# A change to a kernel

A Trainium2 kernel in raw Bass. Each change is traced through the code before it is run; then its result is given, and at the end why.

## The inputs

From the reference program:

~~~python
D_MODEL = 1024
BATCH = 1
SEQ = 2048
DEPTH = 2
DEC_BATCH = 8
DEC_SEQ = 1
PAST_LEN = 2048
PAGE_SIZE = 128
D_MIX = D_MODEL
A_HEADS = 8
A_KV_HEADS = 2
A_HEAD_DIM = 64
A_GROUP = A_HEADS // A_KV_HEADS
A_WIDTH = A_HEADS * A_HEAD_DIM
KV_WIDTH = A_KV_HEADS * A_HEAD_DIM
WINDOW = 128
BLOCK = 128
ROPE_THETA = 10000.0
B_WIDTH = D_MIX // 4
B_HEAD_DIM = 64
B_HEADS = B_WIDTH // B_HEAD_DIM
DECAY_LORA = 32
AAA_LORA = 32
B_SHIFT = 3 * B_WIDTH + DECAY_LORA + AAA_LORA
LNX_EPS = 1e-5 * 8 ** 2
C_WIDTH = D_MIX - A_WIDTH - B_WIDTH
C_BLOCKS = 4
C_BLOCK_DIM = C_WIDTH // C_BLOCKS
CONV_W = 4
LRU_C = 8.0
EPS = 1e-6
IN_SIZES = (A_WIDTH, KV_WIDTH, KV_WIDTH, A_WIDTH, B_SHIFT, B_WIDTH, C_WIDTH, C_WIDTH)
P_IN = sum(IN_SIZES)
IN_OFFSETS = tuple(int(o) for o in np.cumsum(IN_SIZES)[:-1])
B_OFFSETS = (B_WIDTH, 2 * B_WIDTH, 3 * B_WIDTH, 3 * B_WIDTH + DECAY_LORA)
kernel_name = "hymba_swa_rwkv7_rglru_step"
~~~

The reference program's inputs, by name, type and shape:

~~~text
x_prompt: float32 [1, 2048, 1024]
x_sample: float32 [8, 1, 1024]
c_prompt: float32 [1, 1024]
c_sample: float32 [8, 1024]
cache_swa_k: float32 [2, 8, 128, 2, 64]
cache_swa_v: float32 [2, 8, 128, 2, 64]
state_rwkv_shift: float32 [2, 8, 832]
state_rwkv_wkv: float32 [2, 8, 4, 64, 64]
state_lru_conv: float32 [2, 8, 3, 256]
state_lru_h: float32 [2, 8, 256]
norm_pre: float32 [2, 1024]
norm_post: float32 [2, 1024]
w_mod: float32 [2, 1024, 3072]
b_mod: float32 [2, 3072]
w_in: float32 [2, 1024, 2880]
w_out: float32 [2, 1024, 1024]
attn_sinks: float32 [2, 8]
rwkv_mu: float32 [2, 832]
rwkv_w0: float32 [2, 256]
rwkv_w_up: float32 [2, 32, 256]
rwkv_a0: float32 [2, 256]
rwkv_a_up: float32 [2, 32, 256]
rwkv_k_k: float32 [2, 256]
rwkv_k_a: float32 [2, 256]
rwkv_r_k: float32 [2, 4, 64]
rwkv_lnx_w: float32 [2, 256]
rwkv_lnx_b: float32 [2, 256]
lru_conv_w: float32 [2, 4, 256]
lru_conv_b: float32 [2, 256]
lru_gate_a_w: float32 [2, 4, 64, 64]
lru_gate_a_b: float32 [2, 256]
lru_gate_x_w: float32 [2, 4, 64, 64]
lru_gate_x_b: float32 [2, 256]
lru_lambda: float32 [2, 256]
~~~

## The kernel

This version passes the check below. Parts that the changes do not touch are left out, as marked.

~~~python
from contextlib import ExitStack
import numpy as np
import concourse.bass as bass
from concourse import mybir
ALU = mybir.AluOpType
ACT = mybir.ActivationFunctionType
F32 = mybir.dt.float32
BF16 = mybir.dt.bfloat16
AX_X = mybir.AxisListType.X
P = 128
D = 1024
KC = D // P
SEQ = 2048
NT = SEQ // P
# ... lines 15 to 35 left out
C_R, C_K, C_V, C_WA, C_KA, C_Q, C_XC, C_VA, C_GB, C_GC, C_GA = (
# ... lines 37 to 51 left out
def DONE(n):
    return n + 2
def BEFORE(n):
    return n + 1
# ... lines 56 to 60 left out
    def start(self, n):
        self.k, self.base = 0, n * self.per
# ... lines 63 to 68 left out
def over(ap, axis, count):
    v = ap.unsqueeze(axis)
    shape = list(v.shape)
# ... lines 72 to 78 stand in the diff
 gbc_mm gbc_out ga_mm ga_copied ga_out
 rope_ready qT_mm qT_ready kT_ready
 s0_mm s1_mm neg0 neg1 es0 es1 exp0 exp1 pT0_mm pT1_mm pT0_act pT0_dve pT1_act pT1_dve pv_mm yA_tm yAT_mm yA_ready window_moved
 y_mm y_sums y_root yn_ready ynT_mm yB_ready ytm_ready
# ... lines 83 to 89 stand in the diff
POOL_SEMS = "x_root y_root o_root".split()
DVE_SEMS = [k for k in TILE_SEMS + list(TILE_STEPS) if k not in PE_SEMS + ACT_SEMS + POOL_SEMS]
PE_STEPS = """ssq_mm proj_mm perm_mm lora_mm kk_mm lru_mm bonus_mm sa_mm vb_mm sr_mm s_mm mean_mm var_mm pt_mm pv_mm o_mm
 ossq_mm""".split()
ACT_STEPS = """root silu tw sig w kknorm gates lru_exps lru_root exp yroot oroot""".split()
DVE_STEPS = """sq ms h proj xs u kksq bonus_in skk vdiag bonus qrows s_new sr y neg ysq lru_t var pd h_new pt ys osq oms""".split()
SAMPLE_SEMS = ("pe", "act", "dve", "x_s", "in_small", "kv_in", "stored")
def AT(step, l):
    steps = next(x for x in (PE_STEPS, ACT_STEPS, DVE_STEPS) if step in x)
    return l * len(steps) + steps.index(step) + 1
DCHUNKS = [(128 * j, 128) for j in range(6)] + [(C_WA, 64), (C_KA, 128)] + [(C_Q + 128 * j, 128) for j in range(4)] + \
    [(C_XC, 128), (C_XC + 128, 128), (C_VA, 128), (C_GB, 128), (C_GB + 128, 128), (C_GC, 128), (C_GC + 128, 128)] + \
    [(C_GA + 128 * j, 128) for j in range(4)]
DGROUPS = ((C_R, 512, (0, 1, 2, 3)), (C_V, 448, (4, 5, 6, 7)), (C_Q, 512, (8, 9, 10, 11)), (C_XC, 384, (12, 13, 14)),
# ... lines 104 to 108 left out
DVE_X = 11
POOL_T = 3
DVE_T, DVE_L, DVE_D = 23, 14, 50
def program(nc, d):
    with ExitStack() as ctx:
        def sb(name, shape, dt=F32):
            return ctx.enter_context(nc.sbuf_tensor(name, shape, dt))
# ... lines 116 to 134 left out
        hT = sb("hT", [P, 2, KC, P])
        stA = sb("stA", [P, 512])
        stB = sb("stB", [P, 512])
        qk = sb("qk", [P, 640])
        rope = sb("rope", [P, 64])
        pB = sb("pB", [P, 7, P + 1])
# ... lines 141 to 159 left out
        Ub = sb("Ub", [P, PAIRS, HD])
# ... lines 161 to 166 stand in the diff
        flag = sb("flag", [P, 1])
        xsT = sb("xsT", [P, KC, B])
# ... lines 169 to 189 left out
        L = {k: sem("l_" + k) for k in (
            "const", "prm", "win", "wout", "wmod0", "wmod1", "wmod2", "wmod3", "wmod4", "wmod5", "mod_mm", "modT_mm", "row_mm", "row_out", "silu_c", "mod_out", "gpc", "gp_mm",
            "gp_out", "sp1", "sp2", "sp3", "cleared", "settled", "padded", "cast", "state", "x_in", "rope_in", "xr_in", "y_out",
            "dve_t", "dve_x", "pool_t", "pool_x", "pool_w", "act_t", "dve_l", "act_l", "zeros", "layer_end", "dve_d")}
# ... lines 194 to 247 left out
        rowbuf = [hT[:, 0, 4 * b:4 * b + 4, :].rearrange("p k t -> p (k t)") for b in range(2)]
        PS = {k: ctx.enter_context(nc.psum_tensor(k, [P, 512], F32))
              for k in ("G0", "G1", "M0", "M1", "M2", "M3", "M4", "M5")}
        G0, G1, M0, M1, M2, M3, M4, M5 = PS["G0"], PS["G1"], PS["M0"], PS["M1"], PS["M2"], PS["M3"], PS["M4"], PS["M5"]
# ... lines 252 to 254 left out
        def _(sp):
            sp.sem_inc(L["y_out"], 16)
            sp.sem_inc(L["state"], 16)
# ... lines 258 to 261 left out
            for l in range(DEPTH):
                src = d["x_prompt"] if l == 0 else d["x_mid"]
# ... lines 264 to 271 stand in the diff
                    sp.wait_ge(s["y_mm"], DONE(n))
                    sp.dma_start(xr, rows(src, i)).then_inc(L["xr_in"], 16)
# ... lines 274 to 289 stand in the diff
                    sp.dma_start(out[l], carry, allow_slow_non_contiguous=out is d["shift_p"]).then_inc(L["state"], 16)
# ... lines 291 to 319 left out
        def _(pe):
            for name in PE_SEMS:
                pe.sem_inc(s[name], TILE_STEPS.get(name, 1))
            mm = nc.tensor.matmul
            def T(out, in_, rows=P):
                return nc.tensor.transpose(out, in_, ident[0:rows, 0:rows])
            def fill(out, H, col, width, ks):
                for k in ks:
                    last = mm(out[:, 0:width], H[:, k, :], Win[:, k, col:col + width], start=k == 0, stop=k == KC - 1)
                return last
            def channels(out, H, col, width):
                for k in range(KC):
                    last = mm(out[0:width, :], Win[:, k, col:col + width], H[:, k, :], start=k == 0, stop=k == KC - 1)
                return last
# ... lines 334 to 338 left out
            with pe.Fori(0, DEPTH) as l:
# ... lines 340 to 359 left out
                for k in range(KC):
                    last = mm((M1 if k < 4 else M2)[:, P * (k % 4):P * (k % 4) + P],
# ... lines 362 to 365 left out
                def x_lo(m):
                    pe.wait_ge(s["xn_ready"], DONE(m))
                    for k in range(4):
                        last = T(G0[:, P * k:P * k + P], xa[:, P * k:P * k + P])
                    last.then_inc(s["xT_lo"], 1)
                def x_hi(m):
                    pe.wait_ge(s["hT_lo"], DONE(m))
                    for k in range(4, 8):
                        last = T(G0[:, P * (k - 4):P * (k - 4) + P], xa[:, P * k:P * k + P])
                    last.then_inc(s["xT_hi"], 1)
                def fill_rk(m, H):
                    pe.wait_ge(s["hT_hi"], DONE(m))
                    pe.wait_ge(s["gbc_out"], BEFORE(m))
# ... lines 379 to 390 stand in the diff
                    T(M1[:, 0:P], xs[:, 4, :])
                    T(M1[:, P:2 * P], xs[:, 5, :]).then_inc(s["vbT_mm"], 1)
                    pe.wait_ge(s["tw_ready"], DONE(m))
                    pe.wait_ge(s["pT1_act"], BEFORE(m))
                    for k in range(4):
                        last = mm(M0[:, P * k:P * k + P], lora[:, P * k:P * k + P], tw[:, :], start=True, stop=True)
                    last.then_inc(s["lora_mm"], 1)
# ... lines 398 to 406 stand in the diff
                    pe.wait_ge(s["rk_out"], DONE(n))
                    fill(G0, H, C_Q, 512, range(0, 6))
# ... lines 409 to 412 left out
                    fill(G0, H, C_Q, 512, range(6, KC)).then_inc(s["q_mm"], 1)
                    pe.wait_ge(s["bonus_in"], DONE(n))
                    pe.wait_ge(s["xv_out"], DONE(n))
                    mm(G1[:, 0:256], ones, bonv[:, :], start=True, stop=True).then_inc(s["bonus_mm"], 1)
                    pe.wait_ge(s["bd_ready"], DONE(n))
                    pe.wait_ge(s["a_ready"], DONE(n))
                    pe.wait_ge(s["vst_ready"], DONE(n))
                    pe.sem_inc(L["settled"], 1)
                    for w, (x, y) in enumerate(((bti, kap), (kap, bti))):
                        for u in range(U):
                            for r, m in zip(half, (M0, M1)):
# ... lines 424 to 427 left out
                    pe.wait_ge(s["o_ready"], BEFORE(n))
                    pe.sem_inc(L["settled"], 1)
# ... lines 430 to 437 left out
                    def squares(level):
                        pe.sem_inc(L["settled"], 1)
# ... lines 440 to 445 left out
                    def multiply(level):
# ... lines 447 to 450 left out
                        pe.sem_inc(L["settled"], 1)
# ... lines 452 to 461 left out
                    pe.sem_inc(L["settled"], 1)
# ... lines 463 to 472 left out
                    fill(G1, H, C_GA, 512, range(2, 4))
                    multiply(2)
                    squares(3)
                    fill(G1, H, C_GA, 512, range(4, 6))
                    pe.wait_ge(s["rope_ready"], DONE(n))
                    pe.wait_ge(s["bt_out"], DONE(n))
                    T(M3[:, 0:P], qk[:, 512:640])
                    for k in range(4):
                        last = T(M4[:, P * k:P * k + P], qk[:, P * k:P * k + P])
# ... lines 482 to 487 stand in the diff
                    def scores(j, ma, mb):
# ... lines 489 to 495 left out
# ... lines 496 to 506 stand in the diff
                                last = T(m[:, P * k:P * k + P], Pm[:, j, k, P * f:P * f + P])
                        return last
                    def values(j):
                        for k in range(4):
                            g = k % 2
                            for f in range(2):
                                last = mm(G1[:, HD * (4 * j + k):HD * (4 * j + k) + HD], PT[:, f, k, :],
                                          Vt[:, f, HD * g:HD * g + HD], start=f == 0, stop=f == 1)
                        return last
                    def right_side(m):
                        prev = S[:, m % 2]
                        pe.sem_inc(L["settled"], 1)
# ... lines 519 to 525 left out
                    def solve(m):
                        pe.wait_ge(s["rh_ready"], STEP(n, m + 1, 2))
                        pe.sem_inc(L["settled"], 1)
# ... lines 529 to 533 left out
                    def next_state(m):
                        prev = S[:, m % 2]
                        pe.wait_ge(s["u_act"], STEP(n, m + 1, 2))
                        pe.sem_inc(L["settled"], 1)
# ... lines 538 to 558 left out
                    def gates(j):
                        return channels(G0[:, P * j:P * j + P], H, C_GB + P * j, P)
                    pe.wait_ge(L["zeros"], l + 1)
# ... lines 562 to 569 stand in the diff
                        pe.wait_ge(s["hT_hi"], DONE(n + 1))
# ... lines 571 to 585 left out
                    probs(1, M0, M1).then_inc(s["pT1_mm"], 1)
# ... lines 587 to 590 left out
                    pe.wait_ge(s["pT1_act"], DONE(n))
                    pe.wait_ge(s["pT1_dve"], DONE(n))
                    values(1).then_inc(s["pv_mm"], 1)
                    if ahead:
                        fill_rk(n + 1, Hn)
                    pe.wait_ge(s["yA_tm"], DONE(n))
                    pe.wait_ge(s["yn_ready"], DONE(n))
                    for k in range(4):
                        last = T(M4[:, P * k:P * k + P], stA[:, P * k:P * k + P])
                    last.then_inc(s["yAT_mm"], 1)
                    for u in range(U):
# ... lines 602 to 608 stand in the diff
                    pe.wait_ge(s["yB_ready"], DONE(n))
                    def project(h, o):
                        for k in range(KC):
                            last = mm(o[:, :], yT[:, k, :], Wout[:, k, 512 * h:512 * h + 512], start=k == 0,
                                      stop=k == KC - 1)
                        return last
                    project(0, M5).then_inc(s["o0_mm"], 1)
                    if ahead:
                        front(n + 1)
                    project(1, M4).then_inc(s["o1_mm"], 1)
                x_lo(l * NT)
# ... lines 620 to 633 stand in the diff
                for k in range(KC):
                    last = mm(M0[:, 0:B], one, dsq[:, k, :], start=k == 0, stop=k == KC - 1)
                last.then_inc(smp["pe"], 1)
                pe.wait_ge(smp["dve"], AT("h", l))
                def proj_channels(g):
                    first, _, chunks = DGROUPS[g]
                    return to_channels(g, MODG + g, M1, B, [(DCHUNKS[j][0] - first, DCHUNKS[j][1], B * j) for j in chunks])
                for g, (col, width, _) in enumerate(DGROUPS):
                    column_groups((G0, G1)[g % 2][:, 0:width], dhp, lambda k: Win[:, k, col:col + width])\
# ... lines 643 to 649 left out
                for k in range(4):
                    last = mm(M0[:, B * k:B * k + B], lora[:, P * k:P * k + P], dtw[0:64, :], start=True, stop=True)
# ... lines 652 to 662 left out
                pe.wait_ge(smp["act"], AT("kknorm", l))
# ... lines 664 to 678 left out
                mm(M0[:, 0:16], ones, dyv[:, :], start=True, stop=True).then_inc(smp["pe"], 1)
                pe.wait_ge(smp["dve"], AT("ysq", l))
                mm(M0[:, 16:32], ones, dq1[:, :], start=True, stop=True).then_inc(smp["pe"], 1)
# ... lines 682 to 684 left out
                T(M5[:, 0:64], Pd[0:64, 0:P], 64).then_inc(smp["pe"], 1)
# ... lines 686 to 703 left out
        def _(act):
            for name in ACT_SEMS:
                act.sem_inc(s[name], TILE_STEPS.get(name, 1))
# ... lines 707 to 710 left out
            A(identb[:, :], ident, ACT.Copy).then_inc(L["cast"], 1)
            A(mkprev[:, :, :], RB[:, 0:256].rearrange("p (a b) -> p a b", a=2), ACT.Copy).then_inc(L["cast"], 1)
            A(mk[:, P:2 * P], RB[:, 256:384], ACT.Copy).then_inc(L["cast"], 1)
            with act.Fori(0, DEPTH) as l:
                act.wait_ge(s["o1_mm"], BEFORE(l * NT))
# ... lines 716 to 732 left out
                act.wait_ge(L["mod_out"], l + 1)
# ... lines 734 to 740 stand in the diff
                    for k in range(4):
                        last = A(H[:, k, :], G0[:, P * k:P * k + P], ACT.Identity, bias=mod[:, k, 0:1],
                                 scale=gs[:, k, 0:1])
                    last.then_inc(s["hT_lo"], 1)
                def copy_rk(m):
# ... lines 746 to 756 stand in the diff
                    A(tw[32:64, :], xs[32:64, 6, :], ACT.Copy).then_inc(s["tw_ready"], 1)
                def decays(m):
                    act.wait_ge(s["lora_mm"], DONE(m))
                    act.wait_ge(s["y_mm"], BEFORE(m))
                    act.wait_ge(s["ynT_mm"], BEFORE(m))
                    for p in range(PAIRS):
                        last = A(sgw[:, P * p:P * p + P], M0[:, P * p:P * p + P], ACT.Sigmoid, bias=par("w0")[:, p:p + 1])
                    last.then_inc(s["sgw_ready"], 1)
                    for p in range(PAIRS):
                        last = A(av[:, P * p:P * p + P], M0[:, 256 + P * p:256 + P * p + P], ACT.Sigmoid,
                                 bias=par("a0")[:, p:p + 1])
                    last.then_inc(s["a_ready"], 1)
                    act.wait_ge(s["kksum_mm"], DONE(m))
                    A(kkv, M2[:, 0:256], ACT.Sqrt).then_inc(s["kknorm"], 1)
                    act.wait_ge(s["cum_ready"], DONE(m))
# ... lines 772 to 778 stand in the diff
                    act.wait_ge(s["window_moved"], BEFORE(n))
                    A(Vt[:, 1, :], G1[:, 256:384], ACT.Copy).then_inc(s["xv_out"], 1)
# ... lines 781 to 786 left out
                    act.wait_ge(s["q_mm"], DONE(n))
                    A(qk[:, 0:512], G0[:, :], ACT.Copy).then_inc(s["q_out"], 1)
                    def power(level):
# ... lines 790 to 795 left out
                        A(NW[half[0], w:], M0[half[0], 256 * w:512].rearrange("p (w u c) -> p w u c", u=U, c=CH),
                          ACT.Copy).then_inc(s["inv_act"], 1)
                    power(1)
                    act.wait_ge(s["btT_mm"], DONE(n))
                    for r, m in zip(half, (M3, M4)):
                        last = A(bkT[r], m[r, :].rearrange("p (w u c) -> p w u c", w=2, c=HD), ACT.Copy)
# ... lines 802 to 813 left out
                    A(kT[:, P:2 * P], M3[:, 0:P], ACT.Copy).then_inc(s["kT_ready"], 1)
                    A(qT[:, :, :], M4[:, :].rearrange("p (c t) -> p c t", c=4), ACT.Copy).then_inc(s["qT_ready"], 1)
                    act.wait_ge(s["lru_t"], DONE(n))
# ... lines 817 to 823 stand in the diff
                    def exps(j, ma, mb, neg, es, done):
# ... lines 825 to 832 left out
                    def solved(m):
                        act.wait_ge(s["u_mm"], STEP(n, m + 1, 2))
                        for r, o in zip(half, HB):
# ... lines 836 to 843 stand in the diff
                    exps(1, M0, M1, s["neg1"], s["es1"], s["exp1"])
                    solved(1)
                    act.wait_ge(s["pT1_mm"], DONE(n))
                    A(PT[:, 0, :, :], M0[:, :].rearrange("p (k q) -> p k q", k=4), ACT.Copy).then_inc(s["pT1_act"], 1)
                    act.wait_ge(s["ga_copied"], DONE(n))
                    A(stB[:, :], stB[:, :], ACT.Silu).then_inc(s["ga_out"], 1)
# ... lines 850 to 861 stand in the diff
                    if ahead:
                        decays(n + 1)
                    act.wait_ge(s["o1_mm"], DONE(n))
# ... lines 865 to 877 stand in the diff
                A(dsg[:, :, :], pj[:, 15:23, :], ACT.Silu).then_inc(smp["act"], 1)
                act.wait_ge(smp["dve"], AT("xs", l))
                A(dtw[0:32, :], dx[0:32, 6, :], ACT.Tanh)
                A(dtw[32:64, :], dx[32:64, 6, :], ACT.Copy).then_inc(smp["act"], 1)
                act.wait_ge(smp["pe"], AT("lora_mm", l))
                for p in range(PAIRS):
                    A(dw[:, p, :], M0[:, B * p:B * p + B], ACT.Sigmoid, bias=par("w0")[:, p:p + 1])
                    last = A(da[:, p, :], M0[:, 16 + B * p:16 + B * p + B], ACT.Sigmoid, bias=par("a0")[:, p:p + 1])
# ... lines 886 to 911 left out
        def _(pool):
            for name in POOL_SEMS:
                pool.sem_inc(s[name], 1)
# ... lines 915 to 920 left out
            with pool.Fori(0, DEPTH) as l:
                def x_root(m):
                    xlink.start(m)
                    pool.wait_ge(s["x_squared"], DONE(m))
                    pool.sem_inc(L["pool_w"], 1)
# ... lines 926 to 939 stand in the diff
                    link(ts(small[:, 5:6], small[:, 5:6], D * EPS, None, ALU.add))
# ... lines 941 to 948 stand in the diff
            for name in DVE_SEMS:
                dve.sem_inc(s[name], TILE_STEPS.get(name, 1))
# ... lines 951 to 958 left out
            ms(pB[:, :, :], 0.0)
# ... lines 960 to 963 left out
            front = Link(dve, L["dve_x"], DVE_X)
            ll = Link(dve, L["dve_l"], DVE_L)
            dl = Link(dve, L["dve_d"], DVE_D)
            dve.sem_inc(L["layer_end"], 1)
            with dve.Fori(0, DEPTH) as l:
# ... lines 969 to 983 left out
                for g in range(MODG):
                    dve.wait_ge(L["mod_mm"], l * 24 + 4 * (g + 1))
                    cp(rowbuf[g % 2], (G0, G1)[g % 2][:, :]).then_inc(L["row_out"], 1)
# ... lines 987 to 1013 left out
# ... lines 1014 to 1020 stand in the diff
                    dve.wait_ge(s["xT_hi"], DONE(m))
                    for k in range(4, 8):
                        last = ts(H[:, k, :], G0[:, P * (k - 4):P * (k - 4) + P], gs[:, k, 0:1], mod[:, k, 0:1],
                                  ALU.mult, ALU.add)
                    last.then_inc(s["hT_hi"], 1)
                xsk = xs[:, 2:4, :].rearrange("p c t -> p (c t)")
                xsr = xs[:, 0:2, :].rearrange("p c t -> p (c t)")
                xsv = xs[:, 4:6, :].rearrange("p c t -> p (c t)")
# ... lines 1029 to 1034 stand in the diff
                    front(tt(xs[0:64, 6, :], pB[0:64, 6, 0:P], pB[0:64, 6, 1:P + 1], ALU.subtract))
                    front(tt(xs[:, :, :], xs[:, :, :], over(par("mu"), 2, P), ALU.mult))
                    tt(xs[:, 0:6, :], xs[:, 0:6, :], pB[:, 0:6, 1:P + 1], ALU.add)
                    tt(xs[0:64, 6, :], xs[0:64, 6, :], pB[0:64, 6, 1:P + 1], ALU.add).then_inc(s["xs_ready"], 1)
                    dve.wait_ge(s["xs_ready"], DONE(m))
                    cp(pB[:, :, 0:1], pB[:, :, P:P + 1]).then_inc(s["carried"], 1)
                    dve.wait_ge(s["y_mm"], BEFORE(m))
                    front(tt(v3(kkr), xs[:, 2:4, :], over(par("kk"), 2, P), ALU.mult))
                    tt(tmp, kkr, kkr, ALU.mult).then_inc(s["sq_ready"], 1)
                def operands(m):
                    dve.wait_ge(s["sgw_ready"], DONE(m))
                    front(nc.vector.tensor_tensor_scan(cum, con("reset"), sgw, 0.0, ALU.mult, ALU.add))
                    tt(cx, cum, sgw, ALU.subtract).then_inc(s["cum_ready"], 1)
                    dve.wait_ge(s["a_ready"], DONE(m))
                    front(stt(v3(kmod), v3(av), -1.0, over(par("ka"), 2, P), ALU.add, ALU.mult))
                    front(stt(kmod, kmod, 1.0, xsk, ALU.add, ALU.mult))
                    dve.wait_ge(s["kknorm"], DONE(m))
                    front(ts(kkv, kkv, 1e-12, None, ALU.max))
                    front(rcp(kkv, kkv))
                    front(tt(kkv, kkr, kkv, ALU.mult))
                    front(tt(av, av, kkv, ALU.mult))
                    front(tt(v3(bonv[:, :]), xs[:, 0:2, :], over(par("rk"), 2, P), ALU.mult))
# ... lines 1057 to 1059 left out
                    tt(bti, v4(av), v4(Em), ALU.mult)
# ... lines 1061 to 1067 stand in the diff
                    mv = M1[:, 0:256].rearrange("p (a h v) -> p a h v", a=PAIRS, h=2)
# ... lines 1069 to 1071 left out
                    last.then_inc(s["vst_ready"], 1)
                    dve.wait_ge(s["xv_out"], DONE(n))
# ... lines 1074 to 1084 left out
                    tt(bonv[:, :], G1[:, 0:256], xsv, ALU.mult).then_inc(s["bonus_out"], 1)
                    dve.wait_ge(s["gA_mm"], DONE(n))
                    o = CST["mst"][0]
                    later = cst[:, o:o + 512]
# ... lines 1089 to 1094 left out
                    dve.wait_ge(s["o_ready"], BEFORE(n))
# ... lines 1096 to 1100 left out
                    def power_T(level):
                        dve.wait_ge(s["inv_mm"], STEP(n, level, 5))
                        if level == 1:
                            dve.wait_ge(s["q_init"], DONE(n))
                        if level > 1:
                            dve.wait_ge(s["q_mm5"], STEP(n, level - 1, 5))
                        w = 0 if level < 5 else 1
                        cp(NW[half[1], w:], M1[half[1], 256 * w:512].rearrange("p (w u c) -> p w u c", u=U, c=CH))\
                            .then_inc(s["inv_dve"], 1)
                    def product(level):
                        dve.wait_ge(s["q_mm5"], STEP(n, level, 5))
                        for r, m in zip(half, HB):
                            last = tt(Q[r, :, :], Q[r, :, :], m[r, 256:512].rearrange("p (u c) -> p u c", c=CH), ALU.add)
                        last.then_inc(s["q_dve"], 1)
                    power_T(1)
                    dve.wait_ge(s["gC_mm"], DONE(n))
                    for r, m in zip(half, HB):
# ... lines 1118 to 1125 stand in the diff
                    tt(r4[:, :, 0, :], q4[:, :, 1, :], over(rope[:, 32:64], 1, 10), ALU.mult)
                    link(tt(r4[:, :, 1, :], q4[:, :, 0, :], over(rope[:, 32:64], 1, 10), ALU.mult))
                    link(tt(qk[:, :].rearrange("p (h f) -> p h f", f=HALF),
# ... lines 1129 to 1136 stand in the diff
                    stt(lth, la2, 1.0, lth, ALU.add, ALU.mult).then_inc(s["lru_t"], 1)
                    product(3)
                    power_T(4)
                    dve.wait_ge(s["lru_root"], DONE(n))
# ... lines 1141 to 1144 left out
                    product(4)
# ... lines 1146 to 1150 left out
                    power_T(5)
                    def maxima(j, ma, mb, ready, neg):
# ... lines 1153 to 1158 left out
                        link(stt(m4, m4, SCALE, sk, ALU.mult, ALU.max))
# ... lines 1160 to 1168 stand in the diff
                            last = ts(RH[r, :, :], o[r, 0:P].rearrange("p (a b) -> p a b", a=2), -1.0, None, ALU.mult)
                        last.then_inc(s["rh_ready"], 1)
                    def state(m, ready, value):
                        dve.wait_ge(ready, value)
                        pend = Ep[:, :].rearrange("p (a t) -> p a t", a=2)[:, :, CH * m + CH - 1:CH * m + CH]
                        for r, o in zip(half, HB):
# ... lines 1175 to 1182 stand in the diff
                    cp(PT[:, 1, :, :], M4[:, :].rearrange("p (k q) -> p k q", k=4)).then_inc(s["pT0_dve"], 1)
# ... lines 1184 to 1186 left out
                    cp(PT[:, 1, :, :], M1[:, :].rearrange("p (k q) -> p k q", k=4)).then_inc(s["pT1_dve"], 1)
# ... lines 1188 to 1205 left out
                    dve.wait_ge(s["pv_mm"], DONE(n))
                    link(tt(stA[:, :].rearrange("p (k v) -> p k v", v=HD), G1[:, :].rearrange("p (k v) -> p k v", v=HD),
# ... lines 1208 to 1211 left out
                    cp(Vt[:, 0, :], Vt[:, 1, :])
# ... lines 1213 to 1218 stand in the diff
                        last = cp(yb[HD * h:HD * h + HD, :].rearrange("p (u t) -> p u t", t=CH),
# ... lines 1220 to 1228 left out
                    if ahead:
# ... lines 1230 to 1237 left out
                x_mean(l * NT)
# ... lines 1239 to 1249 stand in the diff
                    ins.then_inc(smp["dve"], 1)
                    dve.wait_ge(smp["dve"], AT(step, l))
# ... lines 1252 to 1255 left out
                signal(ts(dr1[:, :], M0[:, 0:B], 1.0 / D, EPS, ALU.mult, ALU.add), "ms")
                dve.wait_ge(smp["act"], AT("root", l))
                dl(rcp(dr2[:, :], dr2[:, :]))
                dl(tt(dh[:, :, :], xsT[:, :, :], over(dr2[:, :], 1, KC), ALU.mult))
                dl(tt(dh[:, :, :], dh[:, :, :], gs[:, :, 1:1 + B], ALU.mult))
                signal(tt(dh[:, :, :], dh[:, :, :], mod[:, 0:8, 1:1 + B], ALU.add), "h")
                for g, (_, width, _) in enumerate(DGROUPS):
                    dve.wait_ge(L["row_mm"], l * (ROWS - MODG) + (g + 1))
                    cp(rowbuf[g % 2][:, 0:width], (G0, G1)[g % 2][:, 0:width]).then_inc(L["row_out"], 1)
# ... lines 1265 to 1289 left out
                dve.wait_ge(smp["act"], AT("kknorm", l))
# ... lines 1291 to 1345 left out
                dve.wait_ge(smp["act"], AT("lru_root", l))
# ... lines 1347 to 1364 left out
                dve.wait_ge(smp["pe"], AT("pv_mm", l))
# ... lines 1366 to 1370 left out
                for h in range(2):
                    dve.wait_ge(L["row_mm"], l * (ROWS - MODG) + (len(DGROUPS) + h + 1))
                    cp(rowbuf[h], (G0, G1)[h][:, :]).then_inc(L["row_out"], 1)
# ... lines 1374 to 1386 left out
def _lay_out(inp):
    f = np.float32
    g = {k: np.ascontiguousarray(np.asarray(v)) for k, v in inp.items()}
    def channels(x, n):
        return x.reshape(DEPTH, n, P).transpose(0, 2, 1)
# ... lines 1392 to 1490 left out
~~~

## The check

Each version is built for the chip and then run in the instruction-level simulator with its race detector on. The run must end, and the outputs must be finite and agree with the reference within bounds. A version can fail by a data race, a semaphore race, a deadlock, NaN or inf, wrong values, a read of memory that it has not written, or a refusal by the build. The simulator fills memory that was never written with NaN and refuses most reads of bytes that still belong to an earlier tile. The race detector takes semaphore waits and drains, with what follows from them, as order. Queue order serves between TensorE's matmuls and transposes, except in the row-tile case below; on another engine it does not order a compute instruction's write after an earlier compute instruction's read, whatever the distance. It also counts as data races, when nothing orders them, two engines on one PSUM bank and 32-partition quadrant, reads included; two matmuls from different row tiles of one tiling mode into one bank and quadrant; and two Pool instructions in which different Q7 cores both read or both write the same 16 partitions, the cores being counted from each operand's start partition. A wait on an engine's compute instruction covers its earlier compute instructions. Most reads of SBUF or PSUM bytes last written under another tensor's name are refused, padding included.

## Change 1, to the kernel above

~~~diff
--- before.py
+++ after.py
@@ -72,7 +72,7 @@
     shape[axis] = count
     return v.to_broadcast(shape)
 TILE_SEMS = """x_squared x_root xn_ready xT_lo xT_hi hT_lo hT_hi
- rk_mm vwk_mm rk_out vwk_out pB_ready q_mm q_out xs_ready carried tw_ready lora_mm vbT_mm vst_ready
+ rk_mm wka_mm wka_out waT_mm v_mm rk_out pB_ready q_mm q_out xs_ready carried tw_ready lora_mm vbT_mm vst_ready
  sq_ready kksum_mm sgw_ready a_ready cum_ready exps_ready bonus_in bd_ready bonus_mm bonus_out
  gA_mm gB_mm gC_mm ntn_ready q_init g_ready gC_ready btT_mm bt_out
  xv_mm xv_out conv_ready lru_mm gates_ready lru_exps lru_t lru_root yC_ready kknorm
@@ -83,7 +83,7 @@
  s_mm o0_mm o1_mm o_squared o_root o_ready""".split()
 TILE_STEPS = {"inv_mm": 5, "inv_act": 5, "inv_dve": 5, "q_mm5": 5, "q_dve": 5, "rh_ready": 2, "rh_mm": 2, "u_mm": 2,
               "u_act": 2, "s_ready": 2}
-ACT_SEMS = """kknorm lru_root hT_lo x_squared rk_out vwk_out pB_ready q_out xv_out tw_ready sgw_ready a_ready
+ACT_SEMS = """kknorm lru_root hT_lo x_squared rk_out wka_out pB_ready q_out xv_out tw_ready sgw_ready a_ready
  exps_ready gbc_out inv_act bt_out gates_ready lru_exps qT_ready kT_ready ga_copied ga_out es0 es1 exp0 exp1
  u_act pT0_act pT1_act yA_ready o_squared""".split()
 PE_SEMS = [k for k in TILE_SEMS + list(TILE_STEPS) if k.endswith("_mm") or k in ("xT_lo", "xT_hi", "q_mm5")]
@@ -161,6 +161,7 @@
         S = sb("S", [P, 2, PAIRS, HD])
         bonv = sb("bonv", [P, 256])
         lh = sb("lh", [P, 2, P])
+        wab = sb("wab", [P, 64])
         expo = sb("expo", [P, 1])
         xcb = sb("xcb", [P, 2, P + 3])
         hcar = sb("hcar", [P, 2])
@@ -264,8 +265,9 @@
                 dst = d["y_prompt"] if l == DEPTH - 1 else d["x_mid"]
                 def rows(x, i):
                     return x[bass.ds(i * P, P), :]
-                def load(i, n):
+                def load_x(i):
                     sp.dma_start(xa[:, :], rows(src, i)).then_inc(L["x_in"], 16)
+                def load_rope(i, n):
                     sp.wait_ge(s["rope_ready"], BEFORE(n))
                     sp.dma_start(rope[:, :], d["rope"][i]).then_inc(L["rope_in"], 16)
                 def residual_and_store(i, n):
@@ -274,16 +276,22 @@
                     sp.wait_ge(s["o_ready"], DONE(n))
                     sp.dma_start(rows(dst, i), ob).then_inc(L["y_out"], 16)
                 sp.wait_ge(L["layer_end"], l + 1)
-                load(0, l * NT)
+                load_x(0)
+                load_rope(0, l * NT)
                 if l == 0:
                     sp.wait_ge(L["mod_mm"], 24 - NWM + 1)
                     sp.dma_start(Win[:, :, :], d["w_in"][0]).then_inc(L["win"], 16)
                     sp.dma_start(Wout[:, :, :], d["w_out"][0]).then_inc(L["wout"], 16)
-                with sp.Fori(0, NT - 1) as i:
+                sp.wait_ge(s["xT_hi"], DONE(l * NT))
+                load_x(1)
+                with sp.Fori(0, NT - 2) as i:
                     n = l * NT + i
-                    sp.wait_ge(s["xT_hi"], DONE(n))
-                    load(i + 1, n + 1)
+                    sp.wait_ge(s["xT_hi"], DONE(n + 1))
+                    load_x(i + 2)
+                    load_rope(i + 1, n + 1)
                     residual_and_store(i, n)
+                load_rope(NT - 1, l * NT + NT - 1)
+                residual_and_store(NT - 2, l * NT + NT - 2)
                 residual_and_store(NT - 1, l * NT + NT - 1)
                 for out, carry in ((d["k_p"], kT[:, 0:P]), (d["v_p"], Vt[:, 0, :]), (d["shift_p"], pB[:, :, 0]),
                                    (d["wkv_p"], S[:, 0, :, :]), (d["conv_p"], xcb[:, :, 0:3]), (d["h_p"], hcar[:, :])):
@@ -379,12 +387,17 @@
                     for j in range(4):
                         last = channels(G0[:, P * j:P * j + P], H, C_R + P * j, P)
                     last.then_inc(s["rk_mm"], 1)
-                def fill_vwk(m, H):
+                def fill_wka(m, H):
+                    pe.wait_ge(s["pT1_act"], BEFORE(m))
+                    fill(M0, H, C_WA, 192, range(KC)).then_inc(s["wka_mm"], 1)
+                def fill_v(m, H):
                     pe.wait_ge(s["yA_tm"], BEFORE(m))
-                    for j in range(2):
-                        channels(G1[:, P * j:P * j + P], H, C_V + P * j, P)
-                    channels(G1[:, 2 * P:3 * P], H, C_WA, 64)
-                    fill(G1[:, 3 * P:4 * P], H, C_KA, P, range(KC)).then_inc(s["vwk_mm"], 1)
+                    channels(G1[:, 0:P], H, C_V, P)
+                    pe.wait_ge(s["wka_out"], DONE(m))
+                    pe.wait_ge(s["pT1_dve"], BEFORE(m))
+                    pe.sem_inc(L["settled"], 1)
+                    T(M1[0:64, 256:256 + P], wab[:, :]).then_inc(s["waT_mm"], 1)
+                    channels(G1[:, P:2 * P], H, C_V + P, P).then_inc(s["v_mm"], 1)
                 def front(m):
                     pe.wait_ge(s["xs_ready"], DONE(m))
                     pe.wait_ge(s["pT1_dve"], BEFORE(m))
@@ -398,9 +411,9 @@
                     pe.wait_ge(s["sq_ready"], DONE(m))
                     pe.wait_ge(s["ytm_ready"], BEFORE(m))
                     mm(M2[:, 0:256], ones, tmp, start=True, stop=True).then_inc(s["kksum_mm"], 1)
-                def tile(n, b, ahead):
+                def tile(n, b, ahead, later):
                     H, Hn = hT[:, b], hT[:, 1 - b]
-                    pe.wait_ge(s["vwk_out"], DONE(n))
+                    pe.wait_ge(s["pB_ready"], DONE(n))
                     for j in range(2):
                         channels(G1[:, P * j:P * j + P], H, C_XC + P * j, P)
                     fill(G1[:, 2 * P:3 * P], H, C_VA, P, range(KC)).then_inc(s["xv_mm"], 1)
@@ -482,6 +495,9 @@
                     last.then_inc(s["qT_mm"], 1)
                     multiply(3)
                     squares(4)
+                    if ahead:
+                        pe.wait_ge(s["q_out"], DONE(n))
+                        x_lo(n + 1)
                     fill(G1, H, C_GA, 512, range(6, 8)).then_inc(s["ga_mm"], 1)
                     multiply(4)
                     squares(5)
@@ -496,11 +512,10 @@
                         return last
                     pe.wait_ge(s["qT_ready"], DONE(n))
                     pe.wait_ge(s["kT_ready"], DONE(n))
+                    if ahead:
+                        x_hi(n + 1)
                     scores(0, M3, M4).then_inc(s["s0_mm"], 1)
                     multiply(5)
-                    if ahead:
-                        pe.wait_ge(s["q_out"], DONE(n))
-                        x_lo(n + 1)
                     def probs(j, ma, mb):
                         for f, m in ((0, ma), (1, mb)):
                             for k in range(4):
@@ -562,8 +577,6 @@
                     pe.wait_ge(s["inv_act"], STEP(n, 5, 5))
                     pe.wait_ge(s["inv_dve"], STEP(n, 5, 5))
                     scores(1, M0, M1).then_inc(s["s1_mm"], 1)
-                    if ahead:
-                        x_hi(n + 1)
                     pe.wait_ge(s["q_dve"], STEP(n, 5, 5))
                     right_side(0)
                     if ahead:
@@ -602,7 +615,8 @@
                         last = T(M3[0:HD, P * u:P * u + P], ytm[:, u, :])
                     last.then_inc(s["ynT_mm"], 1)
                     if ahead:
-                        fill_vwk(n + 1, Hn)
+                        fill_wka(n + 1, Hn)
+                        fill_v(n + 1, Hn)
                     pe.wait_ge(s["yC_ready"], DONE(n))
                     pe.wait_ge(s["s_ready"], STEP(n, 2, 2))
                     pe.wait_ge(s["yA_ready"], DONE(n))
@@ -620,14 +634,15 @@
                 x_hi(l * NT)
                 pe.wait_ge(L["win"], (l + 1) * 16)
                 fill_rk(l * NT, hT[:, 0])
-                fill_vwk(l * NT, hT[:, 0])
+                fill_wka(l * NT, hT[:, 0])
+                fill_v(l * NT, hT[:, 0])
                 pe.wait_ge(L["wout"], (l + 1) * 16)
                 front(l * NT)
                 with pe.Fori(0, NT // 2 - 1) as i:
-                    tile(l * NT + 2 * i, 0, True)
-                    tile(l * NT + 2 * i + 1, 1, True)
-                tile(l * NT + NT - 2, 0, True)
-                tile(l * NT + NT - 1, 1, False)
+                    tile(l * NT + 2 * i, 0, True, True)
+                    tile(l * NT + 2 * i + 1, 1, True, True)
+                tile(l * NT + NT - 2, 0, True, False)
+                tile(l * NT + NT - 1, 1, False, False)
                 one = con("reset")[:, 1:2].to_broadcast([P, P])
                 pe.wait_ge(s["o1_mm"], BEFORE((l + 1) * NT))
                 pe.wait_ge(smp["dve"], AT("sq", l))
@@ -734,7 +749,6 @@
                 act.wait_ge(L["zeros"], l + 1)
                 def x_square(m):
                     act.wait_ge(L["x_in"], (m + 1) * 16)
-                    act.wait_ge(s["rope_ready"], BEFORE(m))
                     A(RB[:, :], xa[:, :], ACT.Square, accum_out=small[:, 0:1]).then_inc(s["x_squared"], 1)
                 def h_lo(m, H):
                     act.wait_ge(s["xT_lo"], DONE(m))
@@ -746,11 +760,15 @@
                     act.wait_ge(s["rk_mm"], DONE(m))
                     act.wait_ge(s["carried"], BEFORE(m))
                     A(pB[:, 0:4, 1:P + 1], G0[:, :].rearrange("p (c t) -> p c t", c=4), ACT.Copy).then_inc(s["rk_out"], 1)
-                def copy_vwk(m):
-                    act.wait_ge(s["vwk_mm"], DONE(m))
-                    A(pB[:, 4:6, 1:P + 1], G1[:, 0:256].rearrange("p (c t) -> p c t", c=2), ACT.Copy)
-                    A(pB[0:64, 6, 1:P + 1], G1[0:64, 256:384], ACT.Copy).then_inc(s["pB_ready"], 1)
-                    A(qk[:, 512:640], G1[:, 384:512], ACT.Copy).then_inc(s["vwk_out"], 1)
+                def copy_wka(m):
+                    act.wait_ge(s["wka_mm"], DONE(m))
+                    A(qk[:, 512:640], M0[:, 64:192], ACT.Copy)
+                    A(wab[:, :], M0[:, 0:64], ACT.Copy).then_inc(s["wka_out"], 1)
+                def copy_v(m):
+                    act.wait_ge(s["waT_mm"], DONE(m))
+                    A(pB[0:64, 6, 1:P + 1], M1[0:64, 256:256 + P], ACT.Copy)
+                    act.wait_ge(s["v_mm"], DONE(m))
+                    A(pB[:, 4:6, 1:P + 1], G1[:, 0:256].rearrange("p (c t) -> p c t", c=2), ACT.Copy).then_inc(s["pB_ready"], 1)
                 def low_rank(m):
                     act.wait_ge(s["xs_ready"], DONE(m))
                     A(tw[0:32, :], xs[0:32, 6, :], ACT.Tanh)
@@ -772,7 +790,7 @@
                     A(Em, cum, ACT.Exp, scale=DECAY)
                     A(Ep[:, :], cum, ACT.Exp, scale=-DECAY)
                     A(Ex, cx, ACT.Exp, scale=-DECAY).then_inc(s["exps_ready"], 1)
-                def tile(n, b, ahead):
+                def tile(n, b, ahead, later):
                     act.wait_ge(s["xv_mm"], DONE(n))
                     act.wait_ge(s["conv_ready"], BEFORE(n))
                     A(xcb[:, :, 3:P + 3], G1[:, 0:256].rearrange("p (c t) -> p c t", c=2), ACT.Copy)
@@ -817,7 +835,7 @@
                     A(lth, lth, ACT.Sqrt).then_inc(s["lru_root"], 1)
                     power(4)
                     if ahead:
-                        x_square(n + 1)
+                        h_lo(n + 1, hT[:, 1 - b])
                     act.wait_ge(s["ga_mm"], DONE(n))
                     A(stB[:, :], G1[:, :], ACT.Copy).then_inc(s["ga_copied"], 1)
                     power(5)
@@ -836,8 +854,6 @@
                             last = A(Ub[r], o[r, 0:P].rearrange("p (a b) -> p a b", a=2), ACT.Copy)
                         last.then_inc(s["u_act"], 1)
                     exps(0, M3, M4, s["neg0"], s["es0"], s["exp0"])
-                    if ahead:
-                        h_lo(n + 1, hT[:, 1 - b])
                     solved(0)
                     act.wait_ge(s["pT0_mm"], DONE(n))
                     A(PT[:, 0, :, :], M3[:, :].rearrange("p (k q) -> p k q", k=4), ACT.Copy).then_inc(s["pT0_act"], 1)
@@ -850,12 +866,16 @@
                     act.wait_ge(s["gbc_mm"], DONE(n))
                     act.wait_ge(s["o1_mm"], BEFORE(n))
                     A(yT[:, 4:8, :], G0[:, :].rearrange("p (c t) -> p c t", c=4), ACT.Silu).then_inc(s["gbc_out"], 1)
+                    if later:
+                        act.wait_ge(s["pv_mm"], DONE(n))
+                        x_square(n + 2)
                     if ahead:
                         copy_rk(n + 1)
                     act.wait_ge(s["yAT_mm"], DONE(n))
                     A(yT[:, 0:4, :], M4[:, :].rearrange("p (c t) -> p c t", c=4), ACT.Copy).then_inc(s["yA_ready"], 1)
                     if ahead:
-                        copy_vwk(n + 1)
+                        copy_wka(n + 1)
+                        copy_v(n + 1)
                         low_rank(n + 1)
                     act.wait_ge(s["o0_mm"], DONE(n))
                     A(RB[:, 0:512], M5[:, :], ACT.Square, accum_out=small[:, 3:4])
@@ -865,13 +885,14 @@
                     A(RB[:, 512:1024], M4[:, :], ACT.Square, accum_out=small[:, 4:5]).then_inc(s["o_squared"], 1)
                 x_square(l * NT)
                 h_lo(l * NT, hT[:, 0])
-                for step in (copy_rk, copy_vwk, low_rank, decays):
+                for step in (copy_rk, copy_wka, copy_v, low_rank, decays):
                     step(l * NT)
+                x_square(l * NT + 1)
                 with act.Fori(0, NT // 2 - 1) as i:
-                    tile(l * NT + 2 * i, 0, True)
-                    tile(l * NT + 2 * i + 1, 1, True)
-                tile(l * NT + NT - 2, 0, True)
-                tile(l * NT + NT - 1, 1, False)
+                    tile(l * NT + 2 * i, 0, True, True)
+                    tile(l * NT + 2 * i + 1, 1, True, True)
+                tile(l * NT + NT - 2, 0, True, False)
+                tile(l * NT + NT - 1, 1, False, False)
                 act.wait_ge(smp["dve"], AT("ms", l))
                 A(dr2[:, :], dr1[:, :], ACT.Sqrt).then_inc(smp["act"], 1)
                 act.wait_ge(smp["dve"], AT("proj", l))
@@ -926,14 +947,14 @@
                     xlink(ts(small[:, 1:2], small[:, 0:1], D * EPS, None, ALU.add))
                     tt(small[:, 7:8], small[:, 1:2], minus, ALU.pow).then_inc(s["x_root"], 1)
                     xlink.end()
-                def tile(n, ahead):
+                def tile(n, later):
                     link.start(n)
-                    if ahead:
-                        x_root(n + 1)
                     pool.wait_ge(s["y_sums"], DONE(n))
                     pool.sem_inc(L["pool_w"], 1)
                     link(ts(small[:, 56:60], small[:, 52:56], HD * LNX_EPS, None, ALU.add))
                     tt(small[:, 56:60], small[:, 56:60], minus.to_broadcast([P, 4]), ALU.pow).then_inc(s["y_root"], 1)
+                    if later:
+                        x_root(n + 2)
                     pool.wait_ge(s["o_squared"], DONE(n))
                     link(tt(small[:, 5:6], small[:, 3:4], small[:, 4:5], ALU.add))
                     pool.sem_inc(L["pool_w"], 1)
@@ -941,8 +962,10 @@
                     tt(small[:, 60:61], small[:, 5:6], minus, ALU.pow).then_inc(s["o_root"], 1)
                     link.end()
                 x_root(l * NT)
-                with pool.Fori(0, NT - 1) as i:
+                x_root(l * NT + 1)
+                with pool.Fori(0, NT - 2) as i:
                     tile(l * NT + i, True)
+                tile(l * NT + NT - 2, False)
                 tile(l * NT + NT - 1, False)
         @block.vector
         def _(dve):
@@ -1014,7 +1037,6 @@
                 dve.wait_ge(L["sp3"], 2 * l + 2)
                 ll.end()
                 def x_mean(m):
-                    front.start(m)
                     dve.wait_ge(s["x_root"], DONE(m))
                     ts(xa[:, :], xa[:, :], small[:, 7:8], ROOT_D, ALU.mult, ALU.mult).then_inc(s["xn_ready"], 1)
                 def h_hi(m, H):
@@ -1029,6 +1051,7 @@
                 v3 = lambda t: t.rearrange("p (c t) -> p c t", c=2)
                 v4 = lambda t: t.rearrange("p (u c) -> p u c", c=CH)
                 def token_shift(m):
+                    front.start(m)
                     dve.wait_ge(s["pB_ready"], DONE(m))
                     dve.wait_ge(s["bonus_out"], BEFORE(m))
                     tt(xs[:, 0:6, :], pB[:, 0:6, 0:P], pB[:, 0:6, 1:P + 1], ALU.subtract)
@@ -1061,7 +1084,7 @@
                     tt(kti, v4(kmod), v4(Em), ALU.mult)
                     tt(rti, v4(xsr), v4(Ep[:, :]), ALU.mult).then_inc(s["bd_ready"], 1)
                     front.end()
-                def tile(n, b, ahead):
+                def tile(n, b, ahead, later):
                     link.start(n)
                     dve.wait_ge(s["vbT_mm"], DONE(n))
                     vv = Vst[:, :, :].rearrange("p (a m) v -> p a m v", m=NCH)
@@ -1118,8 +1141,10 @@
                         last = tt(G3T[r], m[r, 0:256].rearrange("p (u c) -> p u c", c=CH), over(con("mit")[r, r], 1, U),
                                   ALU.mult)
                     last.then_inc(s["gC_ready"], 1)
+                    product(1)
+                    power_T(2)
                     dve.wait_ge(s["q_out"], DONE(n))
-                    dve.wait_ge(s["vwk_out"], DONE(n))
+                    dve.wait_ge(s["wka_out"], DONE(n))
                     dve.wait_ge(L["rope_in"], (n + 1) * 16)
                     q4 = qk[:, :].rearrange("p (h a f) -> p h a f", a=2, f=HALF)
                     r4 = rot.rearrange("p (h a f) -> p h a f", a=2, f=HALF)
@@ -1129,8 +1154,6 @@
                             qk[:, :].rearrange("p (h f) -> p h f", f=HALF), over(rope[:, 0:32], 1, 20), ALU.mult))
                     tt(q4[:, :, 0, :], q4[:, :, 0, :], r4[:, :, 0, :], ALU.subtract)
                     tt(q4[:, :, 1, :], q4[:, :, 1, :], r4[:, :, 1, :], ALU.add).then_inc(s["rope_ready"], 1)
-                    product(1)
-                    power_T(2)
                     product(2)
                     power_T(3)
                     dve.wait_ge(s["lru_exps"], DONE(n))
@@ -1160,9 +1183,9 @@
                         ts(small[:, 16 + 4 * j:20 + 4 * j], m4, -1.0, None, ALU.mult)
                         tt(small[:, 32 + 4 * j:36 + 4 * j], sk, m4, ALU.subtract).then_inc(neg, 1)
                     if ahead:
-                        x_mean(n + 1)
+                        h_hi(n + 1, hT[:, 1 - b])
+                    product(5)
                     maxima(0, M3, M4, s["s0_mm"], s["neg0"])
-                    product(5)
                     def rhs(m):
                         dve.wait_ge(s["rh_mm"], STEP(n, m + 1, 2))
                         for r, o in zip(half, HB):
@@ -1175,8 +1198,6 @@
                             last = tt(S[r, (m + 1) % 2, :, :], o[r, P:2 * P].rearrange("p (a b) -> p a b", a=2),
                                       pend[r].to_broadcast([HD, 2, HD]), ALU.mult)
                         last.then_inc(s["s_ready"], 1)
-                    if ahead:
-                        h_hi(n + 1, hT[:, 1 - b])
                     rhs(0)
                     maxima(1, M0, M1, s["s1_mm"], s["neg1"])
                     dve.wait_ge(s["pT0_mm"], DONE(n))
@@ -1213,6 +1234,8 @@
                     cp(mk[:, 0:P], mkprev[:, 1, :]).then_inc(s["window_moved"], 1)
                     dve.wait_ge(s["gbc_out"], DONE(n))
                     tt(yT[:, 6:8, :], yT[:, 6:8, :], lh[:, :, :], ALU.mult).then_inc(s["yC_ready"], 1)
+                    if later:
+                        x_mean(n + 2)
                     dve.wait_ge(s["ynT_mm"], DONE(n))
                     yb = Ep
                     for h in range(2):
@@ -1239,11 +1262,12 @@
                 h_hi(l * NT, hT[:, 0])
                 token_shift(l * NT)
                 operands(l * NT)
+                x_mean(l * NT + 1)
                 with dve.Fori(0, NT // 2 - 1) as i:
-                    tile(l * NT + 2 * i, 0, True)
-                    tile(l * NT + 2 * i + 1, 1, True)
-                tile(l * NT + NT - 2, 0, True)
-                tile(l * NT + NT - 1, 1, False)
+                    tile(l * NT + 2 * i, 0, True, True)
+                    tile(l * NT + 2 * i + 1, 1, True, True)
+                tile(l * NT + NT - 2, 0, True, False)
+                tile(l * NT + NT - 1, 1, False, False)
                 dve.wait_ge(s["o_ready"], BEFORE((l + 1) * NT))
                 dl.start(l)
                 def signal(ins, step):
~~~

### Trace

1. Hunks in order.
- Semaphore lists: `vwk_mm`/`vwk_out` become `wka_mm`, `wka_out`, `waT_mm`, `v_mm`.
- New `wab` [P,64], 256 bytes per partition.
- SP: `load` splits into `load_x` and `load_rope`; x is loaded one tile further ahead.
- PE: `fill_wka` into M0, `fill_v` into G1 plus a transpose into M1; `tile` waits `pB_ready`; `x_lo`, `x_hi` move earlier.
- ACT: `x_square` loses its `rope_ready` wait and becomes n+2; `h_lo` moves earlier; `copy_wka`, `copy_v` are new.
- Pool: `x_root(n + 2)` follows `y_root`.
- DVE: `front.start` moves into `token_shift`; `product(1)`/`power_T(2)` precede rope; `h_hi`, `product(5)`, `x_mean(n + 2)` move.

2. Names. `wka_mm`, `waT_mm` and `v_mm` end in `_mm`, so PE gives each its opening 1. `wka_out` is in ACT_SEMS. Two net semaphores are added. `DONE(n)` = n+2 matches opening 1 plus n+1 increments.

3. SP counts. x rows per layer: 0, 1, then i+2 = 2..15 for i = 0..13. Rope rows: 0, then 1..14, then 15. Stores: 0..13, 14, 15. All three total 16, so `(m + 1) * 16` holds in both layers. Only one x load is in flight, because `load_x(i + 2)` follows `xT_hi` DONE(n+1), which follows `x_square(n+1)` through `x_root`, `xn_ready`, `x_lo` and `x_hi`. This same chain clears xa of its ACT read, its DVE rewrite and both PE reads before the DMA overwrites it.

4. Counts elsewhere. ACT squares 0, 1 in the opening, then n+2 for n = 0..13, ending at 15; Pool and DVE do likewise. Tile 14 has `ahead` but not `later`; tile 15 has neither. Each `xn_ready` therefore has its one increment.

5. Is small[:, 0:1] or small[:, 7:8] overwritten early? `x_square(n+2)` waits for x_in(n+2), hence for x_hi(n+1), hence for the end of `x_root(n+1)` and `x_mean(n+1)`. In the opening, `x_square(1)` needs the load after `xT_hi(0)`. Both columns are free by then.

6. RB without the rope wait. If `rot` shares RB, `x_square(n+2)` must follow rope(n). ACT has `act.wait_ge(s["pv_mm"], DONE(n))`, and PE waited `rope_ready` DONE(n) before that. Rope(n+1) waits for `q_out(n+1)`, issued later on ACT than this square and covering it. In the opening, `x_square(1)` precedes `q_out(0)`. Across layers, the `o1_mm` wait at ACT's loop top stands after rope. The definition of `rot` is left out, as are other RB views.

7. M0 in `fill_wka`. The last printed reader of the previous tile is ACT's copy to PT; `pT1_act` BEFORE(m) closes it. By then PE has also waited `yn_ready` and `yA_tm`. For the first tile of a layer, `fill_rk` waits `hT_hi` and `x_hi` waited `hT_lo`, covering DVE and ACT setup. Columns: 192 from C_WA hold WA 64 and KA 128, consistent with the 448-wide group at C_V (256+64+128). ACT takes [64:192] into qk and [0:64] into wab. The next M0 write, lora, waits `tw_ready`, later on ACT.

8. wab and M1. `T(M1[0:64, 256:256 + P], wab[:, :])` waits `wka_out`, carried by the wab write. Shapes are [128,64] to [64,128]. M1's previous DVE read is closed by `pT1_dve` BEFORE(m). ACT reads M1 after `waT_mm`; the next write to M1, in `front`, waits `xs_ready`, which follows `pB_ready`, so PE and ACT do not meet in the bank. The next wab write follows ACT's own `waT_mm` wait.

9. G1 and qk. `fill_v` waits `yA_tm`; ACT reads only after `v_mm`, so its M1 read may overlap PE filling G1, a different bank. XC's fill waits `pB_ready`, now on the last G1 reader. qk's k columns are rewritten after `wka_mm`, later in PE order than the previous transposes of qk, which waited `rope_ready`. DVE's rope waits `wka_out`. pB's WAR is held by the `carried` wait in `copy_rk`.

10. G0. `x_lo(n+1)` now precedes the `qT_ready` wait; does something else read G0 after `q_out`? The printed user is q, closed by its wait. The bank of `lru_mm` is left out; the printed lines do not make it G0. `x_hi` waits `hT_lo`; the later gates keep the `hT_hi` wait. ACT and DVE reads of G0 are separated by `xT_hi`. hT[1-b] was last read by tile n-1's matmuls, earlier on PE.

11. Middle tile for a cycle. PE: squares(4), x_lo, ga, multiply(4), squares(5), x_hi, scores(0), multiply(5). ACT: power(4), h_lo, `ga_mm`, power(5). DVE: power_T(5), h_hi, product(5), maxima(0). h_lo needs only x_lo; x_hi needs h_lo; h_hi needs x_hi; product(5) needs multiply(5), which DVE has not blocked, as power_T(5) is already issued. Squares(3) need power_T(2), which now precedes rope and does not need rope. No cycle arises.

12. Tile end. DVE's `x_mean(n+2)` needs Pool past `y_root(n)`; its `y_sums(n)` feeds `yn_ready`, which `ynT_mm` needs and DVE reaches later. ACT's square sits after `gbc_out(n)`, and needs SP only past store n-1. PE's `fill_v` waits ACT's `copy_wka`, which needs `yAT_mm`, already issued. Nothing loops back.

13. Links. `front.start` must not be called with n+2 in between; it now sits with its 11 users in `token_shift`/`operands`. Pool's `link` still has three calls, with `xlink` separate. The moved DVE pieces carry no link except rope and maxima, whose counts stand.

14. Riskiest is the earlier square into RB, closed by the `pv_mm` wait on the printed uses; next the M0/M1 reuse, closed by `pT1_act` and `pT1_dve`. Residual doubt lies in left-out aliases and banks. The forecast is a pass.

Verdict before the run: it passes the check (chance of passing: 76 in 100).

### Result

The version deadlocked.

~~~text
DeadlockException: Deadlock detected!
simulate(): machine quiescent with 45 timeline(s) still parked — deadlock:
  core 0 I-109: parked on SemWait { wait: SyncWait { sync_type: semaphore, id: 191, ant_name: Some("s_o_ready"), wait_mode: sem_ge_imm, wait_value: Some(16), wait_reg: None }, receive_overhead_ns: 0 }
  core 0 I-2353: parked on SemWait { wait: SyncWait { sync_type: semaphore, id: 184, ant_name: Some("s_yB_ready"), wait_mode: sem_ge_reg, wait_value: None, wait_reg: Some("PE_tmp_1811") }, receive_overhead_ns: 29 }
  core 0 I-3815: parked on SemWait { wait: SyncWait { sync_type: semaphore, id: 116, ant_name: Some("s_xs_ready"), wait_mode: sem_ge_reg, wait_value: None, wait_reg: Some("Activation_tmp_3755") }, receive_overhead_ns: 8 }
[cut]
~~~

## Trying a fix

The printed waits, before the cut, put the stop at tile 14 of layer 0: SP needs `o_ready` >= 16, which is `DONE(14)`. PE waits for `yB_ready` of tile 14 and ACT, in `low_rank(15)`, for `xs_ready`; both come from DVE. The DVE `tile` takes the new parameter `later`, but then runs `later = cst[:, o:o + 512]`. This rebinds the name to an access pattern, evidently truthy, so `if later:` no longer tests False at tile 14. The added `x_mean(n + 2)` waits there for `x_root` >= 18, tile 16. Pool's call for tile 14 passes False, so that increment never comes, and DVE stops before `yB_ready`. The flag needs a name of its own. Renaming the parameter is safer than renaming the mask, whose uses are likely in left-out lines.

~~~diff
--- before.py
+++ after.py
@@ -1085,5 +1085,5 @@
                     tt(rti, v4(xsr), v4(Ep[:, :]), ALU.mult).then_inc(s["bd_ready"], 1)
                     front.end()
-                def tile(n, b, ahead, later):
+                def tile(n, b, ahead, mean_later):
                     link.start(n)
                     dve.wait_ge(s["vbT_mm"], DONE(n))
@@ -1235,5 +1235,5 @@
                     dve.wait_ge(s["gbc_out"], DONE(n))
                     tt(yT[:, 6:8, :], yT[:, 6:8, :], lh[:, :, :], ALU.mult).then_inc(s["yC_ready"], 1)
-                    if later:
+                    if mean_later:
                         x_mean(n + 2)
                     dve.wait_ge(s["ynT_mm"], DONE(n))
~~~

DVE now leaves `x_mean(n + 2)` out of tiles 14 and 15, as ACT and Pool do, so each layer has sixteen `xn_ready` increments and tile 14 reaches `yB_ready`. The calls pass the flag by position, and no count or buffer changes. Tiles 0 to 13 ran to their stores, which favours the rest of the change. What remains is a race the deadlock may have hidden, above all on RB or a left-out alias, and the layer boundary. Chance of passing: 80 in 100.

The patched version passed the check.

The run confirms the cause: with the flag under its own name in DVE the check passes, races included; the patched version was not run on a chip. The patch cures the fault, adds no order and gives up no part of the change. The printed `tile` bodies of PE, ACT and Pool show no second assignment to `later`. The forecast's fear of a race on RB or at the layer boundary did not come true under the check.

## Why change 1 failed

The rule is Python name binding, from the code: an assignment in a function body replaces the parameter for every later test of that name. In the first kernel the same assignment was harmless, because no flag had that name.

Pool's opening 1 and sixteen roots give 17, one short of the wait. The eighteenth increment belongs to layer 1, whose x load SP issues only after its `layer_end` wait, which stands behind the stores of layer 0. A chip would hang too (not run): the wait is unsatisfiable, which the Trainium skill's page on debugging hangs lists as a cause.

The trace in hindsight. Step 4 went wrong: "Tile 14 has `ahead` but not `later`", closing with "Each `xn_ready` therefore has its one increment." Its "Pool and DVE do likewise" holds for Pool but not for DVE, whose code goes on to tile 16 from tile 14. It read the call arguments and assumed that the parameter kept its value down to `if later:`. The DVE body prints the assignment directly after `o = CST["mst"][0]`, between the signature and the test. A search for the new parameter's name in each of the four bodies would have shown it. Pool's 17 against DONE(16) = 18 would then have given the deadlock.

Step 12 inherited the error. "Nothing loops back" examined `x_mean(n+2)` only where ACT and Pool emit their matching halves, never in tiles 14 and 15. Step 3's counts for SP are right, and they confirm that no row is loaded for a seventeenth tile within the layer. Step 13's link counts stand, and the patched version keeps them.

To carry over. When a change adds a parameter to an existing builder function, search that function's body for an assignment to the same name before the new test, and run the last trips with the value the test really sees.
